# MoE expert jobs: SwiGLU gate-times-up product for most slabs moved from the vector engine to GPSIMD, with the up projection copied out of PSUM by the scalar engine

A Trainium2 kernel in raw Bass, reviewed for correctness before it was run.

## The reference

~~~python
import jax, jax.numpy as jnp
from jax import lax
import numpy as np
D_MODEL = 1024
BATCH = 1
SEQ = 256
DEPTH = 2
HEAD_DIM = 64
ROPE_THETA = 10000.0
NORM_EPS = 1e-6
GMLP_GROUPS = 4
GMLP_WIDTH = GMLP_GROUPS * HEAD_DIM
GMLP_CHUNK = 128
DIL_CONFIGS = ((128, 1), (512, 4), (2048, 16))
DIL_HEADS_PER_GROUP = 4
DIL_HEADS = DIL_HEADS_PER_GROUP * len(DIL_CONFIGS)
DIL_WIDTH = DIL_HEADS * HEAD_DIM
DIL_OUT_WIDTH = DIL_HEADS_PER_GROUP * HEAD_DIM
EVEN_IN = 2 * GMLP_WIDTH + 3 * DIL_WIDTH
EVEN_OUT = GMLP_WIDTH + DIL_OUT_WIDTH
MOBA_HEADS = 12
MOBA_WIDTH = MOBA_HEADS * HEAD_DIM
MOBA_BLOCK = 256
MOBA_TOPK = 3
MOBA_Q_CHUNK = 16
CONV_WIDTH = 256
CONV_TAPS = 3
ODD_IN = 3 * MOBA_WIDTH + 3 * CONV_WIDTH
ODD_OUT = MOBA_WIDTH + CONV_WIDTH
D_FF = 2816
N_EXPERTS = 8
TOP_K = 2
D_FF_EXPERT = 3584
N_EVEN = (DEPTH + 1) // 2
N_ODD = DEPTH // 2
kernel_name = "hybrid_gmlp_dilated_moba_shortconv_moe"
def rms_norm(x, g):
    xf = x.astype(jnp.float32)
    y = xf * lax.rsqrt(jnp.mean(xf * xf, axis=-1, keepdims=True) + NORM_EPS)
    return (y * g.astype(jnp.float32)).astype(x.dtype)
def rope_tables(seq):
    inv = 1.0 / (ROPE_THETA ** (jnp.arange(0, HEAD_DIM, 2, dtype=jnp.float32) / HEAD_DIM))
    ang = jnp.arange(seq, dtype=jnp.float32)[:, None] * inv[None, :]
    ang = jnp.concatenate([ang, ang], axis=-1)
    return jnp.cos(ang)[:, None, :], jnp.sin(ang)[:, None, :]
def apply_rope(x, cos, sin):
    xf = x.astype(jnp.float32)
    half = HEAD_DIM // 2
    rot = jnp.concatenate([-xf[..., half:], xf[..., :half]], axis=-1)
    return (xf * cos + rot * sin).astype(x.dtype)
def prep_qk(q, k, gq, gk, cos, sin):
    return apply_rope(rms_norm(q, gq), cos, sin), apply_rope(rms_norm(k, gk), cos, sin)
def swiglu(h, wg, wu, wd):
    return (jax.nn.silu(h @ wg) * (h @ wu)) @ wd
def gmlp_spatial_gating(z, v_gain, ws, bs):
    b, s, _ = z.shape
    z = jax.nn.gelu(z)
    u, v = z[..., :GMLP_WIDTH], z[..., GMLP_WIDTH:]
    v = rms_norm(v.reshape(b, s, GMLP_GROUPS, HEAD_DIM), v_gain.reshape(GMLP_GROUPS, HEAD_DIM))
    v = v.reshape(b, s // GMLP_CHUNK, GMLP_CHUNK, GMLP_GROUPS, HEAD_DIM)
    causal = jnp.tril(jnp.ones((GMLP_CHUNK, GMLP_CHUNK), dtype=bool))
    w = jnp.where(causal[None], ws, jnp.zeros_like(ws))
    y = jnp.einsum('gij,bcjgd->bcigd', w, v) + jnp.swapaxes(bs, 0, 1)[:, :, None]
    return u * y.reshape(b, s, GMLP_WIDTH)
def banded_causal_attention(q, k, v, band):
    n, L, h, dh = q.shape
    nb = -(-L // band)
    pad = nb * band - L
    def blocks(t):
        return jnp.pad(t, ((0, 0), (0, pad), (0, 0), (0, 0))).reshape(n, nb, band, h, dh)
    def with_prev(t):
        prev = jnp.pad(t[:, :-1], ((0, 0), (1, 0), (0, 0), (0, 0), (0, 0)))
        return jnp.concatenate([prev, t], axis=2)
    qb, kw, vw = blocks(q), with_prev(blocks(k)), with_prev(blocks(v))
    sc = jnp.einsum('nbqhd,nbkhd->nbhqk', qb, kw, preferred_element_type=jnp.float32) * (HEAD_DIM ** -0.5)
    qi = jnp.arange(band)[:, None] + band
    kj = jnp.arange(2 * band)[None, :]
    dist = qi - kj
    blk = jnp.arange(nb)[:, None, None]
    mask = (dist >= 0) & (dist <= band) & (blk * band - band + kj >= 0)
    sc = jnp.where(mask[None, :, None], sc, -jnp.inf)
    m = jnp.max(sc, axis=-1, keepdims=True)
    p = jnp.exp(sc - m)
    l = jnp.sum(p, axis=-1, keepdims=True)
    o = jnp.einsum('nbhqk,nbkhd->nbhqd', p, vw.astype(jnp.float32)) / l
    lse = (m + jnp.log(l))[..., 0]
    o = o.transpose(0, 1, 3, 2, 4).reshape(n, nb * band, h, dh)[:, :L]
    lse = lse.transpose(0, 1, 3, 2).reshape(n, nb * band, h)[:, :L]
    return o, lse
def to_strided(t, dil):
    b, s, h, dh = t.shape
    return t.reshape(b, s // dil, dil, h, dh).transpose(0, 2, 1, 3, 4).reshape(b * dil, s // dil, h, dh)
def from_strided(t, b, dil):
    rest = t.shape[2:]
    L = t.shape[1]
    t = t.reshape((b, dil, L) + rest)
    t = jnp.moveaxis(t, 1, 2)
    return t.reshape((b, L * dil) + rest)
def dilated_attention(q, k, v):
    b = q.shape[0]
    outs, lses = [], []
    for g, (window, dil) in enumerate(DIL_CONFIGS):
        hs = slice(g * DIL_HEADS_PER_GROUP, (g + 1) * DIL_HEADS_PER_GROUP)
        o, lse = banded_causal_attention(to_strided(q[:, :, hs], dil), to_strided(k[:, :, hs], dil),
                                         to_strided(v[:, :, hs], dil), window // dil)
        outs.append(from_strided(o, b, dil))
        lses.append(from_strided(lse, b, dil))
    w = jax.nn.softmax(jnp.stack(lses, axis=0), axis=0)
    return jnp.sum(w[..., None] * jnp.stack(outs, axis=0), axis=0)
def moba_attention(q, k, v):
    b, s, h, dh = q.shape
    q, k, v = (t.transpose(0, 2, 1, 3) for t in (q, k, v))
    nblk = -(-s // MOBA_BLOCK)
    pad = nblk * MOBA_BLOCK - s
    kb = jnp.pad(k, ((0, 0), (0, 0), (0, pad), (0, 0))).reshape(b, h, nblk, MOBA_BLOCK, dh)
    vb = jnp.pad(v, ((0, 0), (0, 0), (0, pad), (0, 0))).reshape(b, h, nblk, MOBA_BLOCK, dh)
    kmean = jnp.mean(kb.astype(jnp.float32), axis=3)
    pos = jnp.arange(s)
    own = pos // MOBA_BLOCK
    gate = jnp.einsum('bhsd,bhnd->bhsn', q.astype(jnp.float32), kmean)
    fully_past = jnp.arange(nblk)[None, :] < own[:, None]
    gate = jnp.where(fully_past, gate, -jnp.inf)
    top_val, top_idx = lax.top_k(gate, min(MOBA_TOPK, nblk))
    idx = jnp.concatenate([top_idx.astype(jnp.int32),
                           jnp.broadcast_to(own[None, None, :, None], (b, h, s, 1)).astype(jnp.int32)], axis=-1)
    valid = jnp.concatenate([jnp.isfinite(top_val), jnp.ones((b, h, s, 1), dtype=bool)], axis=-1)
    nc = s // MOBA_Q_CHUNK
    def chunks(t):
        return jnp.moveaxis(t.reshape((b, h, nc, MOBA_Q_CHUNK) + t.shape[3:]), 2, 0)
    bi = jnp.arange(b)[:, None, None, None]
    hi = jnp.arange(h)[None, :, None, None]
    offs = jnp.arange(MOBA_BLOCK)
    def attend(args):
        qc, ic, vc, pc = args
        kg = kb[bi, hi, ic]
        vg = vb[bi, hi, ic]
        sc = jnp.einsum('bhqd,bhqjnd->bhqjn', qc, kg, preferred_element_type=jnp.float32) * (HEAD_DIM ** -0.5)
        kpos = ic[..., None] * MOBA_BLOCK + offs
        mask = vc[..., None] & (kpos <= pc[None, None, :, None, None])
        sc = jnp.where(mask, sc, -jnp.inf)
        shp = sc.shape
        p = jax.nn.softmax(sc.reshape(shp[:3] + (-1,)), axis=-1).reshape(shp)
        return jnp.einsum('bhqjn,bhqjnd->bhqd', p, vg.astype(jnp.float32))
    out = lax.map(attend, (chunks(q), chunks(idx), chunks(valid), pos.reshape(nc, MOBA_Q_CHUNK)))
    out = jnp.moveaxis(out, 0, 2).reshape(b, h, s, dh)
    return out.transpose(0, 2, 1, 3)
def short_conv_mixer(bg, cg, xz, w):
    z = cg * xz
    s = z.shape[1]
    zp = jnp.pad(z, ((0, 0), (CONV_TAPS - 1, 0), (0, 0)))
    y = sum(w[t] * zp[:, t:t + s] for t in range(CONV_TAPS))
    return bg * y
def moe_swiglu(h, router_w, wg, wu, wd):
    logits = jnp.einsum('bsd,de->bse', h, router_w, preferred_element_type=jnp.float32)
    top_val, top_idx = lax.top_k(logits, TOP_K)
    gates = jax.nn.softmax(top_val, axis=-1)
    gate = jnp.einsum('bske,bsk->bse', jax.nn.one_hot(top_idx, N_EXPERTS, dtype=jnp.float32), gates).astype(h.dtype)
    out = jnp.zeros_like(h)
    for e in range(N_EXPERTS):
        out = out + gate[..., e:e + 1] * swiglu(h, wg[e], wu[e], wd[e])
    return out
def setup_inputs(seed: int = 0) -> dict:
    key = jax.random.key(seed)
    ks = jax.random.split(key, 22)
    def nrm(k, shape, scale):
        return jax.random.normal(k, shape, jnp.float32) * scale
    def gain(k, shape):
        return 1.0 + 0.02 * jax.random.normal(k, shape, jnp.float32)
    ne, no = N_EVEN, N_ODD
    return {
        'x': nrm(ks[0], (BATCH, SEQ, D_MODEL), 1.0),
        'norm_mix': gain(ks[1], (DEPTH, D_MODEL)),
        'norm_ffn': gain(ks[2], (DEPTH, D_MODEL)),
        'w_in_ab': nrm(ks[3], (ne, D_MODEL, EVEN_IN), D_MODEL ** -0.5),
        'gmlp_v_gain': gain(ks[4], (ne, GMLP_WIDTH)),
        'gmlp_ws': nrm(ks[5], (ne, GMLP_GROUPS, GMLP_CHUNK, GMLP_CHUNK), GMLP_CHUNK ** -0.5),
        'gmlp_bs': 1.0 + 0.1 * jax.random.normal(ks[6], (ne, GMLP_GROUPS, GMLP_CHUNK), jnp.float32),
        'dil_q_gain': gain(ks[7], (ne, HEAD_DIM)),
        'dil_k_gain': gain(ks[8], (ne, HEAD_DIM)),
        'w_out_ab': nrm(ks[9], (ne, EVEN_OUT, D_MODEL), EVEN_OUT ** -0.5),
        'ffn_w_gate': nrm(ks[10], (ne, D_MODEL, D_FF), D_MODEL ** -0.5),
        'ffn_w_up': nrm(ks[11], (ne, D_MODEL, D_FF), D_MODEL ** -0.5),
        'ffn_w_down': nrm(ks[12], (ne, D_FF, D_MODEL), D_FF ** -0.5),
        'w_in_cd': nrm(ks[13], (no, D_MODEL, ODD_IN), D_MODEL ** -0.5),
        'moba_q_gain': gain(ks[14], (no, HEAD_DIM)),
        'moba_k_gain': gain(ks[15], (no, HEAD_DIM)),
        'conv_w': nrm(ks[16], (no, CONV_TAPS, CONV_WIDTH), CONV_TAPS ** -0.5),
        'w_out_cd': nrm(ks[17], (no, ODD_OUT, D_MODEL), ODD_OUT ** -0.5),
        'router_w': nrm(ks[18], (no, D_MODEL, N_EXPERTS), D_MODEL ** -0.5),
        'moe_w_gate': nrm(ks[19], (no, N_EXPERTS, D_MODEL, D_FF_EXPERT), D_MODEL ** -0.5),
        'moe_w_up': nrm(ks[20], (no, N_EXPERTS, D_MODEL, D_FF_EXPERT), D_MODEL ** -0.5),
        'moe_w_down': nrm(ks[21], (no, N_EXPERTS, D_FF_EXPERT, D_MODEL), D_FF_EXPERT ** -0.5),
    }
def reference(x, norm_mix, norm_ffn, w_in_ab, gmlp_v_gain, gmlp_ws, gmlp_bs, dil_q_gain, dil_k_gain,
              w_out_ab, ffn_w_gate, ffn_w_up, ffn_w_down, w_in_cd, moba_q_gain, moba_k_gain, conv_w,
              w_out_cd, router_w, moe_w_gate, moe_w_up, moe_w_down):
    b, s, _ = x.shape
    cos, sin = rope_tables(s)
    for layer in range(DEPTH):
        i = layer // 2
        h = rms_norm(x, norm_mix[layer])
        if layer % 2 == 0:
            p = h @ w_in_ab[i]
            o1 = 2 * GMLP_WIDTH
            o2 = o1 + DIL_WIDTH
            o3 = o2 + DIL_WIDTH
            a_out = gmlp_spatial_gating(p[..., :o1], gmlp_v_gain[i], gmlp_ws[i], gmlp_bs[i])
            q = p[..., o1:o2].reshape(b, s, DIL_HEADS, HEAD_DIM)
            k = p[..., o2:o3].reshape(b, s, DIL_HEADS, HEAD_DIM)
            v = p[..., o3:].reshape(b, s, DIL_HEADS, HEAD_DIM)
            q, k = prep_qk(q, k, dil_q_gain[i], dil_k_gain[i], cos, sin)
            b_out = dilated_attention(q, k, v).reshape(b, s, DIL_OUT_WIDTH).astype(h.dtype)
            x = x + jnp.concatenate([a_out, b_out], axis=-1) @ w_out_ab[i]
            x = x + swiglu(rms_norm(x, norm_ffn[layer]), ffn_w_gate[i], ffn_w_up[i], ffn_w_down[i])
        else:
            p = h @ w_in_cd[i]
            o1 = MOBA_WIDTH
            o2 = 2 * MOBA_WIDTH
            o3 = 3 * MOBA_WIDTH
            o4 = o3 + CONV_WIDTH
            o5 = o4 + CONV_WIDTH
            q = p[..., :o1].reshape(b, s, MOBA_HEADS, HEAD_DIM)
            k = p[..., o1:o2].reshape(b, s, MOBA_HEADS, HEAD_DIM)
            v = p[..., o2:o3].reshape(b, s, MOBA_HEADS, HEAD_DIM)
            q, k = prep_qk(q, k, moba_q_gain[i], moba_k_gain[i], cos, sin)
            c_out = moba_attention(q, k, v).reshape(b, s, MOBA_WIDTH).astype(h.dtype)
            d_out = short_conv_mixer(p[..., o3:o4], p[..., o4:o5], p[..., o5:], conv_w[i])
            x = x + jnp.concatenate([c_out, d_out], axis=-1) @ w_out_cd[i]
            x = x + moe_swiglu(rms_norm(x, norm_ffn[layer]), router_w[i], moe_w_gate[i], moe_w_up[i], moe_w_down[i])
    return x
_drawn_inputs = setup_inputs
def setup_inputs(seed=0):
    import zlib
    import numpy as np
    out = dict(_drawn_inputs(seed))
    spreads = {}
    factors = {'gmlp_v_gain': 3.596,
     'dil_q_gain': 3.278,
     'dil_k_gain': 4.932,
     'moba_q_gain': 8.0,
     'moba_k_gain': 8.0}
    for name, (base, spread) in spreads.items():
        noise = np.random.default_rng([zlib.crc32(name.encode()), seed]).standard_normal(out[name].shape)
        drawn = base * np.exp(spread * noise) if base else spread * noise
        out[name] = __import__('jax').numpy.asarray(drawn.astype(out[name].dtype))
    for name, factor in factors.items():
        out[name] = (out[name] * factor).astype(out[name].dtype)
    return out
~~~

## The kernel before

This version passed the check below.

Parts that the change does not touch are left out, as marked.

~~~python
from contextlib import ExitStack
import numpy as np
import concourse.bass as bass
from concourse import mybir
F32 = mybir.dt.float32
F32R = mybir.dt.float32r
BF16 = mybir.dt.bfloat16
I32 = mybir.dt.int32
ACT = mybir.ActivationFunctionType
ALU = mybir.AluOpType
AX = mybir.AxisListType
P = 128
SEQ, D = 256, 1024
TT = SEQ // P
KD = D // P
HD = 64
HH = HD // 2
GW = 256
GG = 4
HEADS = 12
QW = HEADS * HD
CW = 256
FF = 2816
FE = 3584
NE = 8
EPS = 1e-6
QSCALE = HD ** -0.5
NEG = -1e30
RING = 7
TILE = 4096
UNIT = 1024
SPLITS = 4
AHEAD = 2
SLAB = 512
PHASE, FFN_PHASE = 32, -64
SLABS = FE // SLAB
JOB_TILES = 3 * SLABS
JOB_UNITS = JOB_TILES * TILE // UNIT
JOBS_MAX = NE + 3
JCOLS = JOBS_MAX + 1
C_ID, C_IOTA, C_UP, C_ONE = 0, 128, 256, 384
C_COS, C_SIN, C_LT = 512, 640, 768
C_TOK = C_LT + 64
C_SPARE = C_TOK + 2
C_QUAD = C_SPARE + 1
C_COLS = C_QUAD + 1
QUADS, QROWS = 4, 32
QD = D // QUADS
EMPTY = 1024
M_DIL0, M_DIL1, M_CAUSAL = 0, 384, 1152
M_COLS = M_CAUSAL + 256
R_MIX, R_FFN, R_BS, R_CONV = 0, 16, 32, 36
R_ROWS = R_CONV + 6
B_DQ, B_DK, B_MQ, B_MK, B_GV = 0, 64, 128, 192, 256
# ... lines 55 to 125 left out
def decoder_trunk(nc, x, norm_mix, norm_ffn, w_in_ab, gmlp_v_gain, gmlp_ws, gmlp_bs, dil_q_gain, dil_k_gain,
# ... lines 127 to 130 left out
    U_MOE, T_MOE = len(units), len(tiles)
# ... lines 132 to 135 left out
    with ExitStack() as ctx:
# ... lines 137 to 187 left out
        C_SLOT = (T_MOE - 1) % RING
# ... lines 189 to 208 left out
        msg = at("moe_silu", [2, SLAB], F32, R0 + 8192)
        mh = at("moe_h", [2, SLAB], F32, R0 + 12288)
        mh_lo = at("moe_hT_lo", [2, 4, P], F32R, R1)
        mh_hi = at("moe_hT_hi", [2, 4, P], F32R, R1 + 12288)
# ... lines 213 to 228 left out
        x_rows = nc.dram_tensor("x_quarter_rows", (SEQ * QUADS, QD), F32, kind="Internal").ap()
        slots = nc.dram_tensor("slot_table", (P * JCOLS, 2), F32, kind="Internal").ap()
        sums = nc.dram_tensor("row_sums", (SEQ + P, D), F32, kind="Internal").ap()
        ps = ctx.enter_context(nc.psum_tensor("psum", [P, 8, 512], F32))
        ident = cst[:, C_ID:C_ID + P]
        def sem(name):
            return ctx.enter_context(nc.semaphore(name))
# ... lines 236 to 267 left out
        last_ms, last_std, last_rstd = sem("last_ms"), sem("last_std"), sem("last_rstd")
        xs_turned, row_gain_loaded = sem("xs_quarters_ready"), sem("moe_row_gain_loaded")
        qkT_done, qkT_act, qkT_dve = sem("qkT_done"), sem("qkT_act"), sem("qkT_dve")
        gy_done, gcat_ready = sem("gy_done"), sem("gcat_ready")
        s_done, max_ready, p_ready = sem("scores_done"), sem("max_ready"), sem("probs_ready")
        p_scaled, p_scaled_pool, p_recip = sem("probs_scaled"), sem("probs_scaled_pool"), sem("recip_ready")
        c_p_scaled, c_p_scaled_pool, c_recip = sem("c_probs_scaled"), sem("c_probs_scaled_pool"), sem("c_recip_ready")
        pT_done, pT_ready, o_done, o_ready = sem("probsT_done"), sem("probsT_ready"), sem("o_done"), sem("o_ready")
        ct_done, ct_hi, ct_lo = sem("catT_done"), sem("catT_hi"), sem("catT_lo")
        sum_done, res_added = sem("sum_done"), sem("residual_added")
        fsg_ready, fh_ready, fh_hi_ready, fh_lo_ready = (
            sem("ffn_silu_ready"), sem("ffn_h_ready"), sem("ffn_h_hi"), sem("ffn_h_lo"))
        cv_copied, cv_z, cv_ready = sem("conv_copied"), sem("conv_z_ready"), sem("conv_ready")
        lg_done, diff_ready, exp_ready, sel_ready = sem("logits_done"), sem("diff_ready"), sem("exp_ready"), sem("sel_ready")
        count_ready = sem("count_tables_ready")
        cnt_done, meta_ready = sem("counts_done"), sem("meta_ready")
        pick_ready, gather_done, xg_hi_ready, xg_lo_ready = (
            sem("pick_ready"), sem("gather_done"), sem("xg_hi_ready"), sem("xg_lo_ready"))
        silu_ready, h_ready = sem("silu_ready"), sem("h_ready")
        hT_done, hT_hi, hT_lo = sem("hT_done"), sem("hT_hi"), sem("hT_lo")
        y_act = sem("y_act")
        last_done, last_added = sem("last_done"), sem("last_added")
        last_hi, last_lo = sem("last_hi"), sem("last_lo")
        sums_begun, rows_summed, sums_free, sums_loaded = (
            sem("row_sums_begun"), sem("rows_summed"), sem("row_sums_free"), sem("row_sums_loaded"))
        gate_row_ready, pickT_ready, zeroed = sem("gate_row_ready"), sem("pickT_ready"), sem("zeroed")
        out_stored = sem("out_stored")
        SS, MS, SD, RS = 0, 2, 4, 6
        HSS, HMS, HSD, HRS, HN = 16, 72, 128, 184, 56
        MX, NM, LS, RL = 240, 264, 288, 312
        def head_sums(at_, which, t):
            c = at_ + 8 + (which * TT + t) * HEADS
            return small[:, c:c + HEADS]
        T_SEL, T_RANK, T_GATE, T_LG, T_MX, T_DIFF, T_EXP, T_G1, T_G2, T_DEN = 0, 16, 32, 48, 64, 80, 82, 84, 86, 88
        T_TMP, T_POS, T_OVER, T_OIDX, T_W, T_Q, T_JP = 96, 112, 136, 144, 152, 176, 192
        T_STOK, T_SGATE, T_F, T_CMP, T_CMP2 = 208, 220, 240, 256, 384
        T_PAIR, T_ROW, T_GSLOT, T_SROW = 448, 456, 516, 517
        T_QUADS, T_SLOTS = T_CMP, T_CMP2
        def bank(b, cols=512):
            return ps[:, b, 0:cols]
        def raw_unit(u):
# ... lines 309 to 314 left out
        def split_hi(act, u):
            if u >= U_MOE:
                return
            t, _, _, _, w = units[u]
# ... lines 319 to 322 left out
            if u >= SPLITS:
                act.wait_ge(unit_used, u - SPLITS + 1)
            act.activation(part(wh, u, w), raw_unit(u), ACT.Copy).then_inc(hi_ready, 1)
        def split_lo(dve, u):
            if u >= U_MOE:
                return
            w = units[u][4]
# ... lines 330 to 334 left out
        def moe_split_hi(act, j, v):
            i, q = divmod(v, TILE // UNIT)
            if q == 0:
                act.wait_ge(slot_loaded[i % RING],
                            16 * (T_MOE // RING + i // RING + 1) + j * (16 * JOB_TILES // RING))
            act.wait_ge(unit_used, j * JOB_UNITS + (U_MOE + v - SPLITS + 1))
            act.activation(wh[:, v % SPLITS, :], moe_raw(i, q), ACT.Copy).then_inc(hi_ready, 1)
        def moe_split_lo(dve, j, v):
            i, q = divmod(v, TILE // UNIT)
            dve.wait_ge(hi_ready, j * JOB_UNITS + (U_MOE + v + 1))
            dve.tensor_tensor(wl[:, v % SPLITS, :], moe_raw(i, q), wh[:, v % SPLITS, :].bitcast(F32),
                              ALU.subtract).then_inc(lo_ready, 1)
        job_steps = [("g", 0), ("u", 0)]
        for i in range(1, SLABS):
            job_steps += [("g", i), ("u", i), ("d", i - 1)]
        job_steps += [("d", SLABS - 1)]
        heads_of = [(n // 4, [g * 4 + n % 4 for g in range(3)]) for n in range(8)]
        C_ITEMS = ([(0, h, 3) for h in (0, 1, 6, 7)] + [(1, h, 2) for h in (0, 1, 4, 5, 8, 9)])
        C_N = len(C_ITEMS)
        C_PAIRS = C_N // 2
        C_FILL = ((2, 2), (1, 1), (1, 1), (1, 1), (1, 1))
        CONV_BANK, C_O_BANK = (0, 1, 1), (2, 3, 2, 3, 4)
# ... lines 357 to 390 left out
        P_POOL = (2, 3, 5)
        P_DVE = (0, 1, 4, 6, 7)
        O_PAIRS = 4
# ... lines 394 to 403 left out
        QUARTER_BANKS = (5, 3, 4, 1)
# ... lines 405 to 407 left out
        U_IN, U_FFN = first["in_cd"], first["ffn"]
        PAIR_BANKS = (1, 3, 6, 7)
# ... lines 410 to 415 left out
        def _(sp):
# ... lines 417 to 419 left out
            EARLY = 5
            def job_loads(e, j, static_first, begin=0, stop=JOB_TILES):
                for i in range(begin, stop):
# ... lines 423 to 427 left out
                    else:
                        sp.wait_ge(lo_ready, j * JOB_UNITS + (U_MOE + (i - RING + 1) * (TILE // UNIT)))
                    if kind == "d":
                        src = moe_w_down[0, e, s * SLAB:(s + 1) * SLAB, :]
# ... lines 432 to 476 left out
            with sp.Fori(NE - 1, jobs) as j:
                e = sp.value_load(meta[0:1, bass.ds(j - (NE - 2), 1)], min_val=0, max_val=NE - 1)
                job_loads(bass.ds(e, 1), j, False)
            sp.wait_ge(lo_ready, jobs * JOB_UNITS + (U_MOE - JOB_UNITS + (2 * RING + 1) * (TILE // UNIT)))
            sp.dma_start(raw[0:1, 0, 0:P], const_f32[0:1, 0:P]).then_inc(slot_loaded[0], 16)
            sp.wait_ge(sums_free, jobs)
# ... lines 483 to 490 left out
        def _(pool):
# ... lines 492 to 555 left out
            pool.wait_ge(o_ready, C_PAIRS)
            pool.memset(rt[:, T_GSLOT:T_GSLOT + 1], 0.0).then_inc(zeroed, 1)
            pool.tensor_copy(count_t[:, :, :],
                             cst[:, C_UP:C_UP + 2 * P].rearrange("p (n f) -> p n f", n=2)).then_inc(count_ready, 1)
# ... lines 560 to 583 left out
                pool.wait_ge(slots_written, 16 * 2 * TT)
                pool.dma_start(rt[:, T_SLOTS:T_SLOTS + 2 * JCOLS],
                               slots.rearrange("(p j) c -> p (j c)", p=P)).then_inc(tables_loaded, 16)
                for q in range(QUADS):
                    pool.dma_start(
                        rt[q * QROWS:(q + 1) * QROWS, T_QUADS:T_QUADS + QUADS * 2 * JCOLS].rearrange("p (a f) -> p a f", a=QUADS),
                        slots.rearrange("(a p j) c -> p a (j c)", a=QUADS, p=QROWS)).then_inc(tables_loaded, 16)
            def gather_rows():
                for a in range(QUADS):
                    pool.indirect_dma_start(
                        out=xg_rows[:, a, :], out_offset=None, in_=x_rows[:, :],
                        in_offset=bass.IndirectOffsetOnAxis(ap=slot_row[:, a:a + 1], axis=0),
                        bounds_check=SEQ * QUADS - 1, oob_is_err=False).then_inc(x_rows_gathered, 16)
            def add_rows():
                pool.indirect_dma_start(
                    out=sums[:, :], out_offset=bass.IndirectOffsetOnAxis(ap=home_row[:, 0:1], axis=0),
                    in_=y[:, :], in_offset=None, bounds_check=SEQ + P - 1, oob_is_err=True,
                    compute_op=ALU.add).then_inc(rows_summed, 16)
            pool.wait_ge(sums_begun, 32)
            pool.memset(spare[:, 0:1], 0.0).then_inc(sums_free, 1)
            write_slots()
            load_slots()
            pool.wait_ge(tables_ready, 1)
            pool.tensor_copy(rt[:, T_GSLOT:T_GSLOT + 1], rt[:, T_SGATE:T_SGATE + 1]).then_inc(gate_row_ready, 1)
            pool.tensor_copy(home_row[:, 0:1], homes[:, 0:1]).then_inc(home_ready, 1)
            pool.tensor_copy(slot_row[:, :], slot_quads[:, 1, :]).then_inc(slot_row_ready, 1)
            pool.wait_ge(x_rows_stored, 16 * TT)
            pool.wait_ge(slot_row_ready, 1)
            gather_rows()
            pool.wait_ge(meta_ready, 1)
            jobs = pool.value_load(meta[0:1, 0:1], min_val=NE, max_val=JOBS_MAX)
            with pool.Fori(1, jobs) as j:
                one = pool.snap(pool.to_reg(j))
                pool.wait_ge(zeroed, 1)
                pool.wait_ge(home_ready, one)
                pool.wait_ge(y_act, one)
                add_rows()
                pool.tensor_copy(rt[:, T_GSLOT:T_GSLOT + 1], rt[:, bass.ds(j + T_SGATE, 1)]).then_inc(gate_row_ready, 1)
                added = pool.snap(pool.to_reg(16 * j))
                pool.wait_ge(zeroed, 1)
                pool.wait_ge(rows_summed, added)
                pool.memset(spare[:, 0:1], 0.0).then_inc(sums_free, 1)
                pool.tensor_copy(home_row[:, 0:1], homes[:, bass.ds(j, 1)]).then_inc(home_ready, 1)
                halves = pool.snap(pool.to_reg(2 * j))
                pool.wait_ge(zeroed, 1)
                pool.wait_ge(xg_turned, halves)
                pool.tensor_copy(slot_row[:, :], slot_quads[:, bass.ds(j + 1, 1), :].rearrange("p j a -> p (j a)")).then_inc(
                    slot_row_ready, 1)
                following = pool.snap(pool.to_reg(j + 1))
                pool.wait_ge(zeroed, 1)
                pool.wait_ge(slot_row_ready, following)
                gather_rows()
            pool.tensor_copy(rt[:, T_SROW:T_SROW + 1], rt[:, bass.ds(jobs + (T_STOK - 1), 1)]).then_inc(srow_ready, 1)
            pool.wait_ge(srow_ready, 1)
            for t in range(TT):
                ins = pool.tensor_scalar(pick_t[:, t, :], cst[:, C_IOTA:C_IOTA + P], float(t * P),
                                         rt[:, T_SROW:T_SROW + 1], ALU.add, ALU.is_equal)
            ins.then_inc(pickT_ready, 1)
        @block.tensor
        def _(pe):
            def three(out_, sh, sl, mh_, ml_, start, stop):
                pe.matmul(out_, sh, mh_, start=start, stop=False)
                pe.matmul(out_, sh, ml_, start=False, stop=False)
                return pe.matmul(out_, sl, mh_, start=False, stop=stop)
            def setup_mix():
                pe.wait_ge(ident_loaded, 16)
                pe.wait_ge(mix_loaded, 16)
                pe.transpose(ps[:, 5, 0:16], par_rows[0:16, :], cst[0:16, 0:16]).then_inc(setup_pe, 1)
            def setup_columns():
                pe.wait_ge(par_loaded, 48)
                pe.transpose(ps[:, 6, 0:R_ROWS], par_rows[0:R_ROWS, :], cst[0:R_ROWS, 0:R_ROWS]).then_inc(setup_pe, 1)
            def setup_rows():
                pe.wait_ge(rows_loaded, 80)
                pe.wait_ge(const_loaded, 16)
                pe.matmul(bank(4), cst[0:1, C_ONE:C_ONE + P], row_src[0:1, :], start=True, stop=True).then_inc(setup_pe, 1)
            def setup_ws():
                pe.wait_ge(ws_masked, 1)
# ... lines 661 to 1122 left out
            def first_counts():
                pe.wait_ge(sel_ready, 1)
                pe.wait_ge(count_ready, 1)
                pe.matmul(ps[:, 5, 0:8], up, sel[0], start=True, stop=True).then_inc(cnt_done, 1)
            logits(0)
            raw_T(1)
# ... lines 1129 to 1136 left out
            def transpose_h(j, i):
                pe.wait_ge(h_ready, SLABS * j + (i + 1))
                if i >= 1:
                    pe.wait_ge(hT_lo, SLABS * j + i)
                for c in range(4):
                    mm = pe.transpose(ps[:, 4, c * P:(c + 1) * P], mh[:, i % 2, c * P:(c + 1) * P], ident)
                mm.then_inc(hT_done, 1)
            stay_busy(2)
            first_gather(1)
            def job(j, m):
                for v, (kind, i) in enumerate(job_steps):
                    if kind == "g" and i >= 2:
                        pe.wait_ge(silu_ready, SLABS * j + (i - 1))
                    if kind == "u" and i >= 2:
                        pe.wait_ge(h_ready, SLABS * j + (i - 1))
                    if kind == "d" and i == 0 and m is not None:
                        pe.wait_ge(y_act, m + 1)
                    if kind == "d":
                        pe.wait_ge(hT_lo, SLABS * j + (i + 1))
                    for q in range(4):
                        w = 4 * v + q
                        pe.wait_ge(lo_ready, j * JOB_UNITS + (U_MOE + w + 1))
                        if v == 0 and m is None:
                            pe.wait_ge((first_pair_lo, xg_lo_ready)[q % 2], q // 2 + 1)
# ... lines 1161 to 1197 left out
        def _(act):
# ... lines 1199 to 1217 left out
            def copy_scale(n):
                act.wait_ge(row_scale_done, n)
                act.activation(row_scale[:, 0, :], ps[:, 6, 0:SEQ], ACT.Copy).then_inc(row_scale_ready, 1)
            def begin_x():
                act.preload_act_table(ACT.Sqrt)
# ... lines 1223 to 1285 left out
            def project_ab():
# ... lines 1287 to 1296 left out
                act.wait_ge(setup_pe, 4)
                act.activation(ws_t[:, :, :], ps[:, 5, :].rearrange("p (g f) -> p g f", g=GG), ACT.Copy).then_inc(wsT_ready, 1)
                split_hi(act, U_GV)
                roots(0)
# ... lines 1301 to 1316 left out
                act.activation(uv[:, 0, :], bank(2), ACT.Gelu_apprx_tanh, scale=small[:, RS:RS + 1])
                act.activation(uv[:, 1, :], bank(3), ACT.Gelu_apprx_tanh, scale=small[:, RS + 1:RS + 2]).then_inc(proj_act, 1)
                act.preload_act_table(ACT.Sqrt)
                for u in range(U_V3 + 3, first["out_ab"] + 1):
# ... lines 1321 to 1327 left out
            def heads_T():
                act.wait_ge(unit_used, first["out_ab"])
                for i in (0, 3, 4):
                    which, b0 = heads_order[i]
                    act.wait_ge(qkT_done, i + 1)
                    act.activation((qT, kT)[which][:, 2 * b0:2 * b0 + 2, :],
                                   ps[:, heads_banks[i], :].rearrange("p (b f) -> p b f", b=2), ACT.Copy).then_inc(qkT_act, 1)
                evict(first["out_ab"], 5, 4, 256, 0)
                split_hi(act, first["out_ab"] + 3)
# ... lines 1337 to 1365 left out
            def attention():
# ... lines 1367 to 1372 left out
                def turned(n):
# ... lines 1374 to 1379 left out
                    act.activation(probs_t[:, n % 2, 0:w],
                                   ps[:, b0:b0 + 1 + tt, :].rearrange("p b f -> p (b f)")[:, 0:w],
                                   ACT.Copy).then_inc(pT_ready, 1)
                def out_hi(t):
                    act.wait_ge(o_done, 2 * t + 2)
                    act.wait_ge(s_done, 8)
                    act.activation(act_hi[:, 2:4, t * P:(t + 1) * P], ps[:, 7 - t, 0:2 * P].rearrange("p (b f) -> p b f", b=2),
                                   ACT.Copy).then_inc(ct_hi, 1)
                for n in range(4):
                    exp(n)
# ... lines 1390 to 1404 left out
            def c_heads_q():
                act.wait_ge(lo_ready, tile_last[T_MOE - 1 - RING] + 1)
                for i in range(3):
                    act.wait_ge(qkT_done, 6 + i + 1)
                    act.activation(c_qT[:, 2 * i:2 * i + 2, :], ps[:, 4 + i, :].rearrange("p (b f) -> p b f", b=2),
                                   ACT.Copy).then_inc(qkT_act, 1)
            def c_heads_k(t):
                act.wait_ge(qkT_done, 9 + 2 * t + 1)
                act.activation(c_kT[:, 0:4, t * P:(t + 1) * P], ps[:, k_banks[t][0], :].rearrange("p (b f) -> p b f", b=4),
                               ACT.Copy).then_inc(qkT_act, 1)
                act.wait_ge(qkT_done, 9 + 2 * t + 2)
                act.activation(c_kT[:, 4:6, t * P:(t + 1) * P], ps[:, k_banks[t][1], 0:2 * P].rearrange("p (b f) -> p b f", b=2),
                               ACT.Copy).then_inc(qkT_act, 1)
            def c_exp(n):
                tt, h0, ns = C_ITEMS[n]
# ... lines 1420 to 1427 left out
            def c_turned(n):
# ... lines 1429 to 1432 left out
                w = ns * (tt + 1) * P
                act.activation(c_probs_t[:, n % 2, 0:w], ps[:, 6 + n % 2, 0:w], ACT.Copy).then_inc(pT_ready, 1)
            def c_attention():
                c_heads_q()
# ... lines 1437 to 1457 left out
            def c_cat_T(r):
                if r == 0:
                    act.wait_ge(unit_used, first["out_cd"])
                act.wait_ge(o_ready, 3 + r)
                act.activation(act_hi[:, 2 * r:2 * r + 2, :], c_oT[:, 2 * r:2 * r + 2, :], ACT.Copy).then_inc(ct_hi, 1)
            def cat_T():
                act.wait_ge(ct_done, 1)
                act.wait_ge(s_done, 8)
                act.activation(act_hi[:, 0:2, :], ps[:, 6, :].rearrange("p (b f) -> p b f", b=2), ACT.Copy).then_inc(ct_hi, 1)
            def ffn():
                act.wait_ge(rstd_ready, 2)
                act.wait_ge(unit_used, U_FFN + 4)
                for t in range(TT):
                    act.activation(fh0[:, t, :], bank(t), ACT.Silu, scale=small[:, RS + t:RS + t + 1]).then_inc(silu0_ready, 1)
                for u in range(U_FFN + 8, U_FFN + 12):
                    split_hi(act, u)
                copy_scale(1)
                u = U_FFN + 8
                for s in range(1, len(widths) + 1):
                    if s < len(widths):
                        for bb in range(widths[s] // P):
# ... lines 1479 to 1485 left out
                            act.wait_ge(fh_ready, j + 1)
                            act.activation(fh_hi[:, s % 2, bb, :], fh[:, j % 2, :], ACT.Copy).then_inc(fh_hi_ready, 1)
                            if j == 0:
                                for t in range(TT):
                                    act.wait_ge(h0_done, t + 1)
                                    act.activation(fh_hi[:, 0, :, t * P:(t + 1) * P],
                                                   ps[:, 4 + t, :].rearrange("p (c f) -> p c f", c=4), ACT.Copy).then_inc(h0_hi, 1)
                    for c in range(widths[s - 1] // P):
                        if u + SPLITS < U_IN:
# ... lines 1495 to 1509 left out
            act.wait_ge(cv_ready, 1)
            act.activation(act_hi[:, 6:8, :], conv_y[:, :, :], ACT.Copy).then_inc(ct_hi, 1)
            for u in range(first["out_cd"] + 1, first["moe"]):
                split_hi(act, u + SPLITS)
# ... lines 1514 to 1520 left out
            def scaled(t):
                act.wait_ge(last_rstd, t + 1)
                act.wait_ge(square_done, t + 1)
                act.activation(xs[:, t, :], xres[:, t, :], ACT.Copy, scale=small[:, RS + t:RS + t + 1]).then_inc(xs_rows_ready, 1)
            act.preload_act_table(ACT.Sqrt)
            square(0)
# ... lines 1527 to 1531 left out
            for half in range(2):
                act.wait_ge(xt_done, 15 + half)
                act.activation(raw_t[:, 4 * half:4 * half + 4, P:2 * P], ps[:, 6 + half, :].rearrange("p (k f) -> p k f", k=4),
                               ACT.Copy).then_inc(raw_ready_act, 1)
            square(1)
            root(1)
            scaled(1)
            act.preload_act_table(ACT.Exp)
            def first_gathered():
                for k in range(KD):
                    if k % 2 == 0:
                        act.wait_ge((first_pair_done, gather_done)[k // 2 % 2], k // 4 + 1)
                    g = gain_rows[3] + k
                    ins = act.activation(xg_hi[:, k, :], ps[:, PAIR_BANKS[k // 2], (k % 2) * P:(k % 2 + 1) * P], ACT.Copy,
                                         scale=colpar[:, g:g + 1])
                    if k % 2 == 1:
                        ins.then_inc((first_pair_hi, xg_hi_ready)[k // 2 % 2], 1)
            def gathered(j):
                act.wait_ge(unit_used, j * JOB_UNITS + (U_MOE + 4 * job_steps.index(("u", SLABS - 1)) + 4))
                for half in range(2):
                    k4 = slice(4 * half, 4 * half + 4)
                    act.wait_ge(xg_turned, 2 * j + (half + 1))
                    act.activation(xg_hi[:, k4, :], xg_t[:, k4, :], ACT.Copy).then_inc(xg_hi_ready, 1)
            def turned_h(j, i):
                act.wait_ge(hT_done, SLABS * j + (i + 1))
                act.activation(mh_hi[:, i % 2, :, :], ps[:, 4, :].rearrange("p (c f) -> p c f", c=4), ACT.Copy).then_inc(hT_hi, 1)
            def y_out(m):
                act.wait_ge(unit_used, m * JOB_UNITS + (U_MOE + JOB_UNITS))
                act.wait_ge(gate_row_ready, m + 1)
                act.wait_ge(sums_free, m + 1)
                act.activation(y[:, 0:512], bank(6), ACT.Copy, scale=rt[:, T_GSLOT:T_GSLOT + 1])
                act.activation(y[:, 512:1024], bank(7), ACT.Copy, scale=rt[:, T_GSLOT:T_GSLOT + 1]).then_inc(y_act, 1)
            act.wait_ge(diff_ready, 1)
            for t in range(TT):
# ... lines 1566 to 1570 left out
            def job(j, m):
                if m is not None:
                    y_out(m)
                    moe_split_hi(act, j, SPLITS - 1)
                for v, (kind, i) in enumerate(job_steps):
                    for w in range(4 * v + SPLITS, min(4 * v + 4 + SPLITS, JOB_UNITS + SPLITS - 1)):
                        if kind == "d" and i == SLABS - 2 and w == 4 * v + SPLITS + 2:
                            turned_h(j, SLABS - 1)
                        moe_split_hi(act, j, w)
                    if kind == "g":
                        act.wait_ge(unit_used, j * JOB_UNITS + (U_MOE + 4 * v + 4))
                        if i >= 2:
                            act.wait_ge(h_ready, SLABS * j + (i - 1))
                        act.activation(msg[:, i % 2, :], bank(i % 2), ACT.Silu).then_inc(silu_ready, 1)
                        if m is None and i == 1:
                            act.wait_ge(xs_turned, TT)
                        if i >= 1:
                            turned_h(j, i - 1)
                    if kind == "d" and i == SLABS - 2:
                        gathered(j)
            job(0, None)
            act.wait_ge(meta_ready, 1)
            later = act.value_load(meta[0:1, 5:6], min_val=NE - 1, max_val=JOBS_MAX - 1)
            with act.Fori(0, later) as m:
                job(m + 1, m)
            act.wait_ge(y0_done, later + 1)
            act.wait_ge(gate_row_ready, later + 1)
            act.wait_ge(sums_free, later + 1)
            for half in range(2):
                if half == 1:
                    act.wait_ge(unit_used, later * JOB_UNITS + (U_MOE + JOB_UNITS))
                act.activation(y_hi[:, half * 512:(half + 1) * 512], bank(6 + half), ACT.Copy,
                               scale=rt[:, T_GSLOT:T_GSLOT + 1]).then_inc(last_hi, 1)
        @block.vector
        def _(dve):
            chain = [0]
            def link(ins):
# ... lines 1608 to 1937 left out
            def ffn():
# ... lines 1939 to 1941 left out
                for t in range(TT):
                    dve.wait_ge(silu0_ready, t + 1)
                    dve.tensor_tensor(fh0[:, t, :], fh0[:, t, :], bank(2 + t), ALU.mult).then_inc(h0_ready, 1)
                split_lo(dve, U_FFN + 11)
                dve.wait_ge(row_scale_ready, 1)
# ... lines 1947 to 1993 left out
            def last_residual(t):
# ... lines 1995 to 1998 left out
                for half in range(2):
                    v = xres[:, t, half * 512:(half + 1) * 512]
                    dve.tensor_tensor(v, v, bank(2 * t + half), ALU.add).then_inc(res_added, 1)
            def raw_out(t, halves=(0, 1)):
                for half in halves:
# ... lines 2004 to 2038 left out
            def positions(t):
# ... lines 2040 to 2043 left out
                dve.tensor_scalar(pick[:, t, :], cst[:, C_IOTA:C_IOTA + P], r(T_JP + t * JCOLS), None,
                                  ALU.is_equal).then_inc((first_pick, pick_ready)[t], 1)
            dve.wait_ge(zeroed, 1)
            ranks(0)
            positions(0)
# ... lines 2049 to 2069 left out
                                      ALU.subtract).then_inc(xg_lo_ready, 1)
            def first_gathered():
                for k in range(KD):
                    if k % 2 == 0:
                        dve.wait_ge((first_pair_hi, xg_hi_ready)[k // 2 % 2], k // 4 + 1)
                    g = gain_rows[3] + k
                    ins = dve.scalar_tensor_tensor(
                        out=xg_lo[:, k, :], in0=ps[:, PAIR_BANKS[k // 2], (k % 2) * P:(k % 2 + 1) * P],
                        scalar=colpar[:, g:g + 1], in1=xg_hi[:, k, :].bitcast(F32), op0=ALU.mult, op1=ALU.subtract)
                    if k % 2 == 1:
                        ins.then_inc((first_pair_lo, xg_lo_ready)[k // 2 % 2], 1)
            def turned_h(j, i):
                dve.wait_ge(hT_hi, SLABS * j + (i + 1))
                dve.tensor_tensor(mh_lo[:, i % 2, :, :], ps[:, 4, :].rearrange("p (c f) -> p c f", c=4),
                                  mh_hi[:, i % 2, :, :].bitcast(F32), ALU.subtract).then_inc(hT_lo, 1)
            def gate_times_up(j, v, i):
                dve.wait_ge(silu_ready, SLABS * j + (i + 1))
                dve.wait_ge(unit_used, j * JOB_UNITS + (U_MOE + 4 * v + 4))
                if i >= 2:
                    dve.wait_ge(hT_done, SLABS * j + (i - 1))
                dve.tensor_tensor(mh[:, i % 2, :], msg[:, i % 2, :], bank(2 + i % 2), ALU.mult).then_inc(h_ready, 1)
            def gates():
                dve.tensor_scalar(r2(T_TMP), r2(T_RANK), 0.5, None, ALU.is_lt)
                dve.wait_ge(exp_ready, 1)
                link(dve.tensor_scalar(r(T_DEN, TT), r(T_EXP, TT), 1.0, None, ALU.add))
                link(dve.reciprocal(r(T_G1, TT), r(T_DEN, TT)))
                link(dve.tensor_tensor(r(T_G2, TT), r(T_G1, TT), r(T_EXP, TT), ALU.mult))
                link(dve.tensor_tensor(r2(T_Q), r2(T_SEL), r2(T_TMP), ALU.subtract))
            def job_map():
                c1 = r(T_CMP, 64).rearrange("p (e f) -> p e f", e=NE)
                link(dve.tensor_tensor(c1, r(T_OVER, NE).unsqueeze(1).broadcast_to([P, NE, NE]),
                                       cst[:, C_LT:C_LT + 64].rearrange("p (e f) -> p e f", e=NE), ALU.mult))
                link(dve.tensor_reduce(r(T_OIDX, NE), c1, AX.X, ALU.add))
                for k in range(JOBS_MAX - NE):
                    ins = dve.scalar_tensor_tensor(out=r(T_W + k * NE, NE), in0=r(T_OIDX, NE), scalar=float(k), in1=r(T_OVER, NE),
                                                   op0=ALU.is_equal, op1=ALU.mult)
                link(ins)
                for k in range(JOBS_MAX - NE):
# ... lines 2108 to 2138 left out
            def tables():
                dve.wait_ge(tables_loaded, 16 * (1 + QUADS))
                quads = r(T_QUADS, QUADS * 2 * JCOLS).rearrange("p (a j c) -> p j a c", a=QUADS, j=JCOLS)
                held = r(T_SLOTS, 2 * JCOLS).rearrange("p (j c) -> p c j", j=JCOLS)
                dve.tensor_scalar(slot_quads[:, :, :], quads[:, :, :, 0], float(QUADS), cst[:, C_QUAD:C_QUAD + 1],
                                  ALU.mult, ALU.add)
                dve.tensor_scalar(homes[:, :], held[:, 0, :], cst[:, C_SPARE:C_SPARE + 1], None, ALU.min)
                dve.tensor_copy(r(T_STOK, 2 * JCOLS).rearrange("p (c j) -> p c j", c=2), held).then_inc(tables_ready, 1)
            dve.tensor_scalar(r(T_OVER, NE), ps[:, 5, TT * NE:TT * NE + NE], P + 0.5, None, ALU.is_gt)
            moe_split_lo(dve, 0, 1)
            first_gathered()
            def job(j, m):
                for w in range(AHEAD, SPLITS):
                    moe_split_lo(dve, j, w)
                for v, (kind, i) in enumerate(job_steps):
                    for w in range(4 * v + SPLITS, min(4 * v + 4 + SPLITS, JOB_UNITS + AHEAD)):
                        if kind == "d" and i == SLABS - 2 and w == 4 * v + SPLITS + 2:
                            turned_h(j, SLABS - 1)
                        if kind == "u" and w == 4 * v + SPLITS + 3:
                            gate_times_up(j, v, i)
                        moe_split_lo(dve, j, w)
                    if m is None and (kind, i) == ("u", 1):
                        gates()
                    if m is None and (kind, i) == ("d", 0):
                        job_map()
                    if m is None and (kind, i) == ("u", 2):
                        table_rows()
                    if m is None and (kind, i) == ("g", 4):
                        tables()
                    if m is None and (kind, i) == ("g", 1):
                        dve.wait_ge(xs_turned, TT)
                    if kind == "g" and i >= 1:
                        turned_h(j, i - 1)
                    if kind == "g" and i == SLABS - 1:
                        turn_rows(j)
                    if kind == "d" and i == SLABS - 2:
                        gathered(j + 1)
            job(0, None)
# ... lines 2177 to 2181 left out
            for half in range(2):
                cs = slice(half * 512, half * 512 + 512)
                dve.wait_ge(last_hi, half + 1)
                dve.scalar_tensor_tensor(out=y_lo[:, cs], in0=bank(6 + half), scalar=rt[:, T_GSLOT:T_GSLOT + 1],
                                         in1=y_hi[:, cs].bitcast(F32), op0=ALU.mult, op1=ALU.subtract).then_inc(last_lo, 1)
            dve.wait_ge(sums_loaded, 16)
            for n in range(2 * TT):
                half, t = divmod(n, TT)
                dve.wait_ge(last_done, n + 1)
                v = xres[:, t, half * 512:(half + 1) * 512]
                dve.tensor_tensor(v, v, bank(QUARTER_BANKS[n]), ALU.add).then_inc(last_added, 1)
_INS = ["x", "norm_mix", "norm_ffn", "w_in_ab", "gmlp_v_gain", "gmlp_ws", "gmlp_bs", "dil_q_gain", "dil_k_gain",
        "w_out_ab", "ffn_w_gate", "ffn_w_up", "ffn_w_down", "w_in_cd", "moba_q_gain", "moba_k_gain", "conv_w",
        "w_out_cd", "router_w", "moe_w_gate", "moe_w_up", "moe_w_down"]
def kernel(**inputs):
# ... lines 2197 to 2200 left out
    for name in _INS:
        a = np.ascontiguousarray(inputs[name])
        arrays[f"in_{name}"] = a
        args.append(nc.dram_tensor(f"in_{name}", a.shape, mybir.dt.from_np(a.dtype), kind="ExternalInput").ap())
    for name, a in zip(("const_f32", "const_mask"), constant_tables()):
        arrays[name] = a
        args.append(nc.dram_tensor(name, a.shape, mybir.dt.from_np(a.dtype), kind="ExternalInput").ap())
    args.append(nc.dram_tensor("out", (1, SEQ, D), F32, kind="ExternalOutput").ap())
# ... lines 2209 to 2212 left out
~~~

## The change

The change takes load off the vector engine in the MoE phase. GPSIMD cannot read PSUM, so for slabs 0 to 5 of every expert job the scalar engine copies the up projection from its PSUM bank into `mh` and signals `up_ready`. GPSIMD then multiplies `msg` by `mh` in place and signals `h_ready`; only the last slab stays on the vector engine, reading PSUM directly. The GPSIMD products are placed among the routing-table writes, loads and row gathers that this engine already performs.

~~~diff
--- before.py
+++ after.py
@@ -282,9 +282,9 @@
         count_ready = sem("count_tables_ready")
         cnt_done, meta_ready = sem("counts_done"), sem("meta_ready")
         pick_ready, gather_done, xg_hi_ready, xg_lo_ready = (
             sem("pick_ready"), sem("gather_done"), sem("xg_hi_ready"), sem("xg_lo_ready"))
-        silu_ready, h_ready = sem("silu_ready"), sem("h_ready")
+        silu_ready, up_ready, h_ready = sem("silu_ready"), sem("up_copied"), sem("h_ready")
         hT_done, hT_hi, hT_lo = sem("hT_done"), sem("hT_hi"), sem("hT_lo")
         y_act = sem("y_act")
         last_done, last_added = sem("last_done"), sem("last_added")
         last_hi, last_lo = sem("last_hi"), sem("last_lo")
@@ -598,19 +598,36 @@
                 pool.indirect_dma_start(
                     out=sums[:, :], out_offset=bass.IndirectOffsetOnAxis(ap=home_row[:, 0:1], axis=0),
                     in_=y[:, :], in_offset=None, bounds_check=SEQ + P - 1, oob_is_err=True,
                     compute_op=ALU.add).then_inc(rows_summed, 16)
+            def first_gate_times_up(i):
+                pool.wait_ge(silu_ready, i + 1)
+                pool.wait_ge(up_ready, i + 1)
+                pool.tensor_tensor(mh[:, i % 2, :], msg[:, i % 2, :], mh[:, i % 2, :], ALU.mult).then_inc(h_ready, 1)
+            def gate_times_up(j, i):
+                gate = pool.snap(pool.to_reg(SLABS * j + (i + 1)))
+                pool.wait_ge(zeroed, 1)
+                pool.wait_ge(silu_ready, gate)
+                up = pool.snap(pool.to_reg((SLABS - 1) * j + (i + 1)))
+                pool.wait_ge(zeroed, 1)
+                pool.wait_ge(up_ready, up)
+                pool.tensor_tensor(mh[:, i % 2, :], msg[:, i % 2, :], mh[:, i % 2, :], ALU.mult).then_inc(h_ready, 1)
             pool.wait_ge(sums_begun, 32)
             pool.memset(spare[:, 0:1], 0.0).then_inc(sums_free, 1)
+            first_gate_times_up(0)
             write_slots()
+            first_gate_times_up(1)
             load_slots()
+            first_gate_times_up(2)
             pool.wait_ge(tables_ready, 1)
             pool.tensor_copy(rt[:, T_GSLOT:T_GSLOT + 1], rt[:, T_SGATE:T_SGATE + 1]).then_inc(gate_row_ready, 1)
             pool.tensor_copy(home_row[:, 0:1], homes[:, 0:1]).then_inc(home_ready, 1)
             pool.tensor_copy(slot_row[:, :], slot_quads[:, 1, :]).then_inc(slot_row_ready, 1)
             pool.wait_ge(x_rows_stored, 16 * TT)
             pool.wait_ge(slot_row_ready, 1)
             gather_rows()
+            for i in range(3, SLABS - 1):
+                first_gate_times_up(i)
             pool.wait_ge(meta_ready, 1)
             jobs = pool.value_load(meta[0:1, 0:1], min_val=NE, max_val=JOBS_MAX)
             with pool.Fori(1, jobs) as j:
                 one = pool.snap(pool.to_reg(j))
@@ -618,8 +635,9 @@
                 pool.wait_ge(home_ready, one)
                 pool.wait_ge(y_act, one)
                 add_rows()
                 pool.tensor_copy(rt[:, T_GSLOT:T_GSLOT + 1], rt[:, bass.ds(j + T_SGATE, 1)]).then_inc(gate_row_ready, 1)
+                gate_times_up(j, 0)
                 added = pool.snap(pool.to_reg(16 * j))
                 pool.wait_ge(zeroed, 1)
                 pool.wait_ge(rows_summed, added)
                 pool.memset(spare[:, 0:1], 0.0).then_inc(sums_free, 1)
@@ -632,8 +650,10 @@
                 following = pool.snap(pool.to_reg(j + 1))
                 pool.wait_ge(zeroed, 1)
                 pool.wait_ge(slot_row_ready, following)
                 gather_rows()
+                for i in range(1, SLABS - 1):
+                    gate_times_up(j, i)
             pool.tensor_copy(rt[:, T_SROW:T_SROW + 1], rt[:, bass.ds(jobs + (T_STOK - 1), 1)]).then_inc(srow_ready, 1)
             pool.wait_ge(srow_ready, 1)
             for t in range(TT):
                 ins = pool.tensor_scalar(pick_t[:, t, :], cst[:, C_IOTA:C_IOTA + P], float(t * P),
@@ -1585,8 +1605,13 @@
                         if m is None and i == 1:
                             act.wait_ge(xs_turned, TT)
                         if i >= 1:
                             turned_h(j, i - 1)
+                    if kind == "u" and i < SLABS - 1:
+                        act.wait_ge(unit_used, j * JOB_UNITS + (U_MOE + 4 * v + 4))
+                        if i >= 2:
+                            act.wait_ge(hT_done, SLABS * j + (i - 1))
+                        act.activation(mh[:, i % 2, :], bank(2 + i % 2), ACT.Copy).then_inc(up_ready, 1)
                     if kind == "d" and i == SLABS - 2:
                         gathered(j)
             job(0, None)
             act.wait_ge(meta_ready, 1)
@@ -2084,10 +2109,10 @@
                                   mh_hi[:, i % 2, :, :].bitcast(F32), ALU.subtract).then_inc(hT_lo, 1)
             def gate_times_up(j, v, i):
                 dve.wait_ge(silu_ready, SLABS * j + (i + 1))
                 dve.wait_ge(unit_used, j * JOB_UNITS + (U_MOE + 4 * v + 4))
-                if i >= 2:
-                    dve.wait_ge(hT_done, SLABS * j + (i - 1))
+                dve.wait_ge(hT_done, SLABS * j + (i - 1))
+                dve.wait_ge(h_ready, SLABS * j + i)
                 dve.tensor_tensor(mh[:, i % 2, :], msg[:, i % 2, :], bank(2 + i % 2), ALU.mult).then_inc(h_ready, 1)
             def gates():
                 dve.tensor_scalar(r2(T_TMP), r2(T_RANK), 0.5, None, ALU.is_lt)
                 dve.wait_ge(exp_ready, 1)
@@ -2153,9 +2178,9 @@
                 for v, (kind, i) in enumerate(job_steps):
                     for w in range(4 * v + SPLITS, min(4 * v + 4 + SPLITS, JOB_UNITS + AHEAD)):
                         if kind == "d" and i == SLABS - 2 and w == 4 * v + SPLITS + 2:
                             turned_h(j, SLABS - 1)
-                        if kind == "u" and w == 4 * v + SPLITS + 3:
+                        if kind == "u" and i == SLABS - 1 and w == 4 * v + SPLITS + 3:
                             gate_times_up(j, v, i)
                         moe_split_lo(dve, j, w)
                     if m is None and (kind, i) == ("u", 1):
                         gates()
~~~

## The check

The check is the build for the chip, then a run in the instruction-level simulator with its race detector on. The run must end, and the outputs must be finite and agree with the reference within bounds. The ways it can end:

A. it passes
B. a data race: two accesses to the same memory (SBUF, PSUM or DRAM) that nothing orders, a PSUM bank conflict among them
C. a semaphore race: a wait that different increments can meet, or an increment or clear that is not ordered with a wait and can change what the wait sees
D. deadlock or hang: instructions wait on each other for ever, whether the build finds the cycle, the simulator stops, or the run times out
E. NaN or inf turns up in an output or on the way
F. wrong values: finite, but they differ from the reference by more than the check allows
G. a read of memory that was never written or still holds another tile's data, or an access out of bounds
H. the build refuses the kernel: no space, an operand or instruction that the hardware rules do not allow, or a check of the builder such as low-precision accumulation
I. the chip stops the program with an error

## The review, before the run

The numbers used below: `SLABS` is 7, a job has 21 steps of 4 units, and `job_steps` starts g0(0), u0(1), g1(2), u1(3), d0(4), g2(5), u2(6).

**Counts.** `up_ready` rises 6 times per job, and the waits are `i + 1` and `(SLABS - 1) * j + (i + 1)`. These agree. `h_ready` still rises 7 times per job, 6 from Pool and 1 from DVE. DVE's increment is held by `dve.wait_ge(h_ready, SLABS * j + i)` with i = 6, so it follows all of Pool's. Pool's first increment of the next job needs a later silu. ACT issues that silu only after `turned_h(j, SLABS - 1)`, which needs slab 6 transposed. The two incrementing engines are therefore ordered.

**`mh`.** ACT's copy into `mh[:, i % 2, :]` must follow the PE transpose of slab i-2. The new line `act.wait_ge(hT_done, SLABS * j + (i - 1))` covers i >= 2. For i = 0 and 1, ACT has already waited for the previous job's slab 6 transpose. DVE's slab 6 write waits for slab 4's transpose. Safe.

**`msg`.** ACT overwrites it at g(i) after `h_ready >= SLABS * j + (i - 1)`, which now means that Pool finished reading. Safe.

**PSUM banks 2 and 3.** PE rewrites them at u(i) after `h_ready` shows slab i-2 finished, which implies that ACT's copy finished. ACT reads after the whole step's `unit_used`. Safe. Pool touches only SBUF, as the Trainium skill's page "PSUM — Partial Sum Buffer" requires.

**Later jobs.** In the Pool loop, slab 0 follows `add_rows()` and slabs 1 to 5 follow the next gather. `y_act`, `sums_free`, `xg_turned` and `x_rows_gathered` depend only on earlier work. No cycle was found there.

**Job 0, Pool's program order.** This place deserves the least trust. The stream is `first_gate_times_up(0)`, `write_slots()`, `first_gate_times_up(1)`, `load_slots()`, `first_gate_times_up(2)`, then the wait on `tables_ready`. Pool waits block everything behind them.

`write_slots()` scatters the token/gate pairs to rows of `slots`. Its body is not shown. Its data should come from DVE's `table_rows()`, which runs at `(kind, i) == ("u", 2)`, step 6, after that step's `moe_split_lo` calls. What DVE needs to get there:

- At step 5 (g2) DVE executes `turned_h(0, 1)`, which waits for `hT_hi >= 2`.
- ACT raises `hT_hi` to 2 in its own `turned_h(0, 1)` at g2, after `hT_done >= 2`.
- PE raises `hT_done` to 2 in `transpose_h(0, 1)`, after `pe.wait_ge(h_ready, SLABS * j + (i + 1))`, which is 2.
- The second `h_ready` increment is Pool's `first_gate_times_up(1)`, queued behind `write_slots()`.

The cycle is Pool (rows from `table_rows`) → DVE (`hT_hi` 2) → ACT (`hT_done` 2) → PE (`h_ready` 2) → Pool. At that point `h_ready` stays at 1. ACT also stops before the high parts of units 28 to 31, which DVE's step 6 needs before `table_rows()`.

The old code had no such cycle, because DVE made slab 1's product itself at u1, before g2. The inputs ready by d0 (`gates`, `job_map`) would not block; only a dependence on `table_rows` does. The name, `T_ROW`/`T_PAIR` and the chain to `tables()` at g4 all point to that dependence.

The later pair is better placed. `tables()` at g4 comes before DVE's `turned_h(0, 3)`, so products 0 to 2 ahead of `tables_ready` can suffice, provided PE transposes slab 3 only after the g4 units. Product 1 has no such slack before `write_slots()`.

**Numerics.** The fp32 copy followed by an fp32 multiply gives the same product. Shapes and dtypes match, and no uninitialised read was found.

Chances: A 0.12, B 0.04, C 0.03, D 0.76, E 0.01, F 0.02, G 0.01, H 0.01, I 0.00.

Forecast: D

## The result

The version deadlocked.

~~~text
DeadlockException: Deadlock detected!
simulate(): machine quiescent with 18 timeline(s) still parked — deadlock:
  core 0 I-250: parked on SemWait { wait: SyncWait { sync_type: semaphore, id: 120, ant_name: Some("lo_ready"), wait_mode: sem_ge_imm, wait_value: Some(156), wait_reg: None }, receive_overhead_ns: 0 }
  core 0 I-3872: parked on SemWait { wait: SyncWait { sync_type: semaphore, id: 233, ant_name: Some("h_ready"), wait_mode: sem_ge_imm, wait_value: Some(2), wait_reg: None }, receive_overhead_ns: 12 }
  core 0 I-6083: parked on SemWait { wait: SyncWait { sync_type: semaphore, id: 234, ant_name: Some("hT_done"), wait_mode: sem_ge_imm, wait_value: Some(2), wait_reg: None }, receive_overhead_ns: 8 }
  core 0 I-6085: parked on DeviceAcquire { device: Engine { engine: Activation, component: WAIT_STAGE }, role: OTHER, parts: DeviceParts { mask: 65535, mode: 0 } }
  core 0 I-686: parked on SemWait { wait: SyncWait { sync_type: semaphore, id: 176, ant_name: Some("slots_indexed"), wait_mode: sem_ge_imm, wait_value: Some(1), wait_reg: None }, receive_overhead_ns: 8 }
  core 0 I-7763: parked on SemWait { wait: SyncWait { sync_type: semaphore, id: 235, ant_name: Some("hT_hi"), wait_mode: sem_ge_imm, wait_value: Some(2), wait_reg: None }, receive_overhead_ns: 7 }
  core 0 I-7765: parked on DeviceAcquire { device: Engine { engine: DVE, component: WAIT_STAGE }, role: OTHER, parts: DeviceParts { mask: 65535, mode: 0 } }
  core 0 I-7767: parked on DeviceAcquire { device: Engine { engine: DVE, component: WAIT_STAGE }, role: OTHER, parts: DeviceParts { mask: 65535, mode: 0 } }
  core 0 I-7769: parked on DeviceAcquire { device: Engine { engine: DVE, component: WAIT_STAGE }, role: OTHER, parts: DeviceParts { mask: 65535, mode: 0 } }
  core 0 I-7771: parked on DeviceAcquire { device: Engine { engine: DVE, component: WAIT_STAGE }, role: OTHER, parts: DeviceParts { mask: 65535, mode: 0 } }
  core 0 I-7772: parked on DeviceAcquire { device: Engine { engine: DVE, component: WAIT_STAGE }, role: OTHER, parts: DeviceParts { mask: 65535, mode: 0 } }
  core 0 I-7774: parked on DeviceAcquire { device: Engine { engine: DVE, component: WAIT_STAGE }, role: OTHER, parts: DeviceParts { mask: 65535, mode: 0 } }
  core 0 I-7775: parked on DeviceAcquire { device: Engine { engine: DVE, component: WAIT_STAGE }, role: OTHER, parts: DeviceParts { mask: 65535, mode: 0 } }
  core 0 I-7776: parked on DeviceAcquire { device: Engine { engine: DVE, component: WAIT_STAGE }, role: OTHER, parts: DeviceParts { mask: 65535, mode: 0 } }
[cut]
~~~

## The repair

A later version passed the same check. Against the failing version:

~~~diff
--- before.py
+++ after.py
@@ -608,31 +608,32 @@
                 pool.wait_ge(zeroed, 1)
                 pool.wait_ge(silu_ready, gate)
                 up = pool.snap(pool.to_reg((SLABS - 1) * j + (i + 1)))
                 pool.wait_ge(zeroed, 1)
                 pool.wait_ge(up_ready, up)
                 pool.tensor_tensor(mh[:, i % 2, :], msg[:, i % 2, :], mh[:, i % 2, :], ALU.mult).then_inc(h_ready, 1)
             pool.wait_ge(sums_begun, 32)
             pool.memset(spare[:, 0:1], 0.0).then_inc(sums_free, 1)
             first_gate_times_up(0)
+            first_gate_times_up(1)
             write_slots()
-            first_gate_times_up(1)
+            first_gate_times_up(2)
             load_slots()
-            first_gate_times_up(2)
+            first_gate_times_up(3)
             pool.wait_ge(tables_ready, 1)
             pool.tensor_copy(rt[:, T_GSLOT:T_GSLOT + 1], rt[:, T_SGATE:T_SGATE + 1]).then_inc(gate_row_ready, 1)
             pool.tensor_copy(home_row[:, 0:1], homes[:, 0:1]).then_inc(home_ready, 1)
             pool.tensor_copy(slot_row[:, :], slot_quads[:, 1, :]).then_inc(slot_row_ready, 1)
             pool.wait_ge(x_rows_stored, 16 * TT)
             pool.wait_ge(slot_row_ready, 1)
+            first_gate_times_up(4)
             gather_rows()
-            for i in range(3, SLABS - 1):
-                first_gate_times_up(i)
+            first_gate_times_up(5)
             pool.wait_ge(meta_ready, 1)
             jobs = pool.value_load(meta[0:1, 0:1], min_val=NE, max_val=JOBS_MAX)
             with pool.Fori(1, jobs) as j:
                 one = pool.snap(pool.to_reg(j))
                 pool.wait_ge(zeroed, 1)
                 pool.wait_ge(home_ready, one)
                 pool.wait_ge(y_act, one)
                 add_rows()
                 pool.tensor_copy(rt[:, T_GSLOT:T_GSLOT + 1], rt[:, bass.ds(j + T_SGATE, 1)]).then_inc(gate_row_ready, 1)
~~~

## Which parts matter

Each of these was run through the same check:

- only the part of the repair at lines 617 to 620 (from `write_slots()`) of the failing version: failed with a data race ("RaceCondition: Single-core race (core 0) / WRITE(moe_h_113) without proper synchronization with prior op READ(moe_h_113) which is PE instruction #2735, but this WRITE is only synchronized with PE instructions through #2734. / Prior Instruction I-4062 :  PE Matmult wait:S[hT_lo]>=3 out=[dt.float32@psum_set+2048:[[4096, 128], [1, 128]]] in=[dt.float32@const_53_set:[[836, 128], [1, 128]], dt.float32@moe_h_113_set+512:[[1024, 128], [1, 128]]] start_tensor_calc=True stop_tensor_calc=True is_transpose=True tile_size=(128, 128) tile_position=(0, 0) ")
- only the part of the repair at lines 627 to 629 (from `gather_rows()`) of the failing version: deadlocked, as before

## Why

**Fault.** In job 0, Pool's program order is `first_gate_times_up(0)`, `write_slots()`, `first_gate_times_up(1)`. Pool must get through the waits in `write_slots()` and issue the slot-table scatter before it makes slab 1's product. The scatter needs a value that, by DVE's order of work, comes after slab 1 has been transposed.

**Order of events.** The steps are g0(0), u0(1), g1(2), u1(3), d0(4), g2(5), u2(6).

- Pool raises `h_ready` to 1 with product 0, then parks on `slots_indexed` >= 1. That wait is on a left-out line, but the message places it. PE passed `transpose_h(0, 0)`, which needs 1, and is parked on `h_ready` >= 2. So Pool is after product 0 and before product 1, which leaves `write_slots()`.
- PE finishes the units of step 5 and then enters `transpose_h(0, 1)`, which waits for `pe.wait_ge(h_ready, SLABS * j + (i + 1))`, that is 2. The holder of that increment is Pool's product 1, later in Pool's code than its wait.
- ACT at step 5 passes its `unit_used` wait and parks in `turned_h(0, 1)` on `hT_done` >= 2. PE's increment comes at the end of `transpose_h(0, 1)`, after PE's wait.
- DVE at step 5 parks in `turned_h(0, 1)` on `hT_hi` >= 2. ACT's increment comes after ACT's wait.
- DVE calls `table_rows()` at step 6, after that wait. It is the evident source of `slots_indexed`. Its body is left out, so this is inferred from the parked waits and from the runs of parts.

The cycle is Pool, DVE, ACT, PE, Pool. The parked `lo_ready` >= 156 is most likely a weight load waiting for DVE, and so a victim. DVE had made 28 MoE low parts (units 0 to 27).

In the old version DVE made slab 1's product itself at u1, step 3, before its own `turned_h(0, 1)`. Pool's wait in `write_slots()` then held up nothing that DVE needs to reach `table_rows()`.

**Repair.** The line that removes the cycle is `first_gate_times_up(1)` placed above `write_slots()`. It needs only silu 2 and up copy 2, which ACT makes by step 3. This is a real cure, because `h_ready` reaches 2 whatever `write_slots()` waits for.

**Runs of parts.** Lines 617 to 620 alone got past the deadlock. The race names a transpose waiting for `hT_lo` >= 3 and reading `moe_h` at offset 512, which fits `transpose_h(0, 3)`, slot 1. That race comes from the split. The hunk adds `first_gate_times_up(3)`, while the unrepaired `for i in range(3, SLABS - 1)` runs product 3 again. The second run's waits (4 and 4) are already met, so nothing orders its write after PE's read. The writing instruction is not named in the text shown.

Lines 627 to 629 alone leave product 1 behind `write_slots()` and deadlock as before. They have nothing to do with the cycle. With the other hunk they keep product 3 from running twice; alone they drop it.

Moving products 2, 3 and 4 earlier looks like pacing. `tables()` at g4 precedes DVE's `turned_h(0, 3)`. The parked ACT shows that PE transposes slab 1 after the units of step 5, so, if slab 3 follows the units of g4 in the same way, products 0 to 2 should be enough to reach `tables_ready`. The smallest repair, moving only `first_gate_times_up(1)` above `write_slots()`, was not run.

**Not settled.** The exact increment of `slots_indexed`, the four timelines that were cut, and whether the smallest repair passes.

## On a chip

Yes, it would hang: four engines wait on semaphores whose increments each stand behind another's wait, so the run would end in an execution timeout. This rests on the code's wait order and on the Trainium skill's page "Debugging Trainium Hangs", which lists an unsatisfiable set of semaphore waits as a cause of hangs.

## The review in hindsight

The review forecast the deadlock and named the cycle that the message shows: `h_ready` 2, `hT_done` 2, `hT_hi` 2, with Pool held inside `write_slots()`.

The deciding step was to write out Pool's job 0 stream in order and ask what `write_slots()` needs: "The second `h_ready` increment is Pool's `first_gate_times_up(1)`, queued behind `write_slots()`." It also placed `table_rows()` at step 6 and `turned_h(0, 1)` at step 5 on DVE, which closes the loop. It also compared this with the old code, where DVE made slab 1's product before g2.

The dependence of `write_slots()` on `table_rows()` lay in left-out lines. The review said so, and the parked wait on `slots_indexed` agrees with it. Its proviso for the `tables_ready` wait, that PE transposes after the units of the g step, is supported for slab 1 by where ACT was parked. No real flaw shows.

## What to carry to other kernels

When work moves to another engine's in-order stream, list every wait that now stands in front of it. Trace each such wait to its producer, and check that the producer can get there without the moved work. Matching totals of increments and waits do not show this: here the counts agreed and the order alone made the cycle. When part of a reordering is tried alone, check first that each piece of work still runs exactly once.
